# A change to a kernel

A Trainium2 kernel in raw Bass. Each change is traced through the code before it is run; then its result is given, and at the end why.

## The inputs

From the reference program:

~~~python
D_MODEL = 1024
BATCH = 1
SEQ = 1024
DEPTH = 2
MIX_WIDTH = D_MODEL
A_WIDTH = MIX_WIDTH // 2
B_WIDTH = MIX_WIDTH - A_WIDTH
A_HEADS = 4
A_V_HEAD = A_WIDTH // A_HEADS
A_QK_HEAD = A_V_HEAD // 2
B_HEAD = 64
B_Q_HEADS = B_WIDTH // B_HEAD
B_KV_HEADS = 2
B_REP = B_Q_HEADS // B_KV_HEADS
GRID_W = 64
ROPE_THETA = 10000.0
NUM_BUCKETS = 32
MAX_DISTANCE = 128
Q_BLOCK = 128
EPS = 1e-6
SPLIT_SIZES = [A_WIDTH, A_WIDTH, A_WIDTH, A_WIDTH,
               B_WIDTH, B_KV_HEADS * B_HEAD, B_KV_HEADS * B_HEAD, B_WIDTH]
IN_COLS = sum(SPLIT_SIZES)
SPLIT_POINTS = [int(v) for v in np.cumsum(SPLIT_SIZES)[:-1]]
D_MIX = D_MODEL
A_WIDTH_2 = D_MIX // 2
A_GROUPS = 8
A_GDIM = A_WIDTH_2 // A_GROUPS
CHUNK = 128
B_HEADS = 8
HEAD_DIM = (D_MIX - A_WIDTH_2) // B_HEADS
B_WIDTH_2 = B_HEADS * HEAD_DIM
IDX_HEADS = 8
IDX_DIM = HEAD_DIM
TOPK_MAX = 256
LN_EPS = 1e-5
ALPHA = (2.0 * DEPTH) ** 0.25
BETA = (8.0 * DEPTH) ** -0.25
D_IN = sum(SPLITS)
_drawn_inputs = setup_inputs
def setup_inputs(seed=0):
    out = dict(first_inputs(seed))
    for name, value in second_inputs(seed + 1).items():
        if name != "x":
            out[name + "_2"] = value
    return out
def setup_inputs(seed=0):
    import zlib
    import numpy as np
    out = dict(_drawn_inputs(seed))
    spreads = {}
    factors = {'q_norm_g': 8.0,
     'k_norm_g': 8.0,
     'v_norm_g_2': 31.692,
     'v_norm_b_2': 29.407,
     'b_spatial_2': 8.0}
    for name, (base, spread) in spreads.items():
        noise = np.random.default_rng([zlib.crc32(name.encode()), seed]).standard_normal(out[name].shape)
        drawn = base * np.exp(spread * noise) if base else spread * noise
        out[name] = __import__('jax').numpy.asarray(drawn.astype(out[name].dtype))
    for name, factor in factors.items():
        out[name] = (out[name] * factor).astype(out[name].dtype)
    return out
~~~

## The kernel

This version passes the check below. Parts that the changes do not touch are left out, as marked.

~~~python
import math
from contextlib import ExitStack
import numpy as np
import concourse.bass as bass
from concourse import mybir
ALU = mybir.AluOpType
ACT = mybir.ActivationFunctionType
F32 = mybir.dt.float32
F32R = mybir.dt.float32r
I32 = mybir.dt.int32
BF16 = mybir.dt.bfloat16
I16 = mybir.dt.int16
U16 = mybir.dt.uint16
AX = mybir.AxisListType.X
P = 128
BANK = 512
D = 1024
S = 1024
T = S // P
K = D // P
HALF = S // BANK
DEPTH = 2
HD = 64
A_HEADS = 4
# ... lines 25 to 33 left out
EARLY = 2
_named = {}
def unique(name):
    _named[name] = _named.get(name, 0) + 1
    return name if _named[name] == 1 else f"{name}_{_named[name]}"
class Phase:
    stale = []
    def __init__(self, nc, joins=None, continued=False):
        self.nc, self.joins, self.continued = nc, joins, continued
        self.ctx = joins.ctx if joins else ExitStack()
        self.sems = joins.sems if joins else []
# ... lines 45 to 68 left out
class Seam:
    def __init__(self, ph, pv_done, products, o_read, y_done, pairs, mixed, gates, scored, scores, turned, turns, read_last):
        self.ph, self.pv_done, self.products, self.o_read = ph, pv_done, products, o_read
# ... lines 72 to 82 stand in the diff
class IndexSeam:
    def __init__(self, ph, hi_done, lo_done, turned, stacks, sc_done, units, relued, summed, rows, cut):
        self.ph, self.hi_done, self.lo_done, self.turned, self.stacks = ph, hi_done, lo_done, turned, stacks
        self.sc_done, self.units, self.relued, self.summed, self.rows, self.cut = sc_done, units, relued, summed, rows, cut
# ... lines 87 to 96 left out
    def __init__(self, eng, sem):
        self.eng, self.sem, self.n = eng, sem, 0
# ... lines 99 to 103 left out
    rows = S // HD
# ... lines 105 to 110 left out
    ss = np.stack([-s, s], axis=-1).reshape(S, HD)
# ... lines 112 to 129 left out
def build(nc, a, out):
    with ExitStack() as ctx:
        def sb(name, shape, dt=F32, c=ctx):
            return c.enter_context(nc.sbuf_tensor(unique(name), shape, dt))
        ps = ctx.enter_context(nc.psum_tensor("ps", [P, 8, BANK], F32))
        ident = sb("ident", [P, P])
        ones_mean = sb("ones_mean", [P, P])
        nhalf = sb("nhalf", [P, 1])
        env = dict(ps=ps, ident=ident, ones_mean=ones_mean, nhalf=nhalf, sb=sb,
                   xcur=nc.dram_tensor("xcur", [S, D], F32, kind="Internal").ap(),
                   bias_rows=nc.dram_tensor("bias_rows", [A_HEADS, 2 * S], F32, kind="Internal"),
                   bias_tiles=nc.dram_tensor("bias_tiles", [A_HEADS * P, 2 * S - P], F32, kind="Internal").ap(),
                   gates=nc.dram_tensor("gates", [2, 8, P, BANK], F32, kind="Internal").ap(),
# ... lines 143 to 149 left out
        first = ctx.enter_context(ExitStack())
        env["cos_sin"] = sb("cos_sin_t", [P, T, 2, HD], c=first)
        hs = ExitStack()
        hh, hl = both_halves(nc, hs)
        early = early_chunks(nc, a, hs, "w_in", 0, 2048)
# ... lines 155 to 163 left out
def opening_phase(nc, a, env, x_from, gain_cols, hh, hl, early):
# ... lines 165 to 171 left out
    Q = T // 2
    with ExitStack() as c:
        def sb(name, shape, dt=F32):
            return c.enter_context(nc.sbuf_tensor(unique(name), shape, dt))
        onehot = sb("onehot", [NUM_BUCKETS, 2 * S])
        relb = sb("relb", [NUM_BUCKETS, A_HEADS])
        rows = sb("rows", [A_HEADS, 2 * S])
# ... lines 179 to 194 left out
        ss = sb("n_ss", [P, T])
        var = sb("n_var", [P, T])
        rstd = sb("n_rstd", [P, T])
        ps, ident, nhalf = env["ps"], env["ident"], env["nhalf"]
# ... lines 199 to 342 left out
                step(nc.vector.tensor_tensor(env["neg_lam"][:, :], dots[:, :, 1], dots[:, :, 0], ALU.subtract))
# ... lines 344 to 348 left out
class Early:
    def __init__(self, nc, tile, weights, both):
        self.weights, self.tile, self.both, self.begun = weights, tile, both, ()
        self.hi, self.lo = both[:, 0, :, :], both[:, 1, :, :]
        self.more = []
        self.slots = [(tile[:, i, :], nc.alloc_semaphore(unique("early_in"))) for i in range(EARLY)]
# ... lines 355 to 369 left out
    def arrived(self, eng, ch, w_in, size):
        if ch < EARLY:
            eng.wait_ge(self.slots[ch][1], 16)
        elif ch < self.loaded():
# ... lines 374 to 388 stand in the diff
    items = [(bq, 8, 0), (bkv, 2, 1)]
    units = [(t, j) for t in range(T) for j in range(2)]
    def opens(g):
        return K * (g + 1) + R - 1
    SQUARES, POWER = opens(BKV), opens(BKV) + 4
    turns_at = {ch: t for t, ch in enumerate([28, 29, 30, 31, 32, 33, 34, 36])}
    with ExitStack() as c:
        def sb(name, shape, dt=F32):
            return c.enter_context(nc.sbuf_tensor(unique(name), shape, dt))
        raw = early.ring(sb("w_raw", [P, R - EARLY, BANK]), R)
        wh, wl = early.halves(sb("w_hi", [P, R - EARLY, BANK], F32R), sb("w_lo", [P, R - EARLY, BANK], F32R), R)
        SPLIT = early.split()
        th = sb("p_tanh", [P, 2, BANK])
        ada_w = sb("ada_w", [P, 2, BANK])
        ada_acc = sb("ada_acc", [P, 2, BANK])
        tabs = sb("r_tabs", [P, T, 2, 2, HD])
# ... lines 405 to 432 stand in the diff
                    g, k = divmod(ch, K)
                    if ch >= R + SPLIT:
                        sp.wait_ge(lo_done, ch - R + 1 - SPLIT)
                    c0, n = columns[g]
                    if ch >= early.loaded():
                        sp.dma_start(raw(ch)[:, 0:n], a["w_in"][l, k * P:(k + 1) * P, c0:c0 + n]).then_inc(w_in[ch % R], 16)
                    for i, gate in enumerate(gates):
                        if ch == opens(gate) + R:
                            for b in range(8):
                                sp.wait_ge(dve_emptied, dve_base[gate] + b + 1)
                                sp.dma_start(env["gates"][i, b], into[gate][:, b, :]).then_inc(gate_out, 16)
                if l == 0:
                    src = env["bias_rows"].ap()
                    shifted = bass.AP(tensor=src.tensor, offset=P - 1, ap=[[2 * S, A_HEADS], [-1, P], [1, 2 * S - P]])
                    sp.dma_start(env["bias_tiles"].rearrange("(h p) m -> h p m", p=P),
                                 shifted).then_inc(env["bias_ready"], 16)
                sp.wait_ge(gate_out, 16 * 16)
            @ph.block.scalar
            def _(act):
                def split(ch):
                    n = columns[ch // K][1]
                    early.arrived(act, ch, w_in, R)
                    if ch >= R:
# ... lines 456 to 462 stand in the diff
                        if g in gates:
                            u = tanh_base[g] + b
                            act.wait_ge(bank_done, early.made(8 * g + 7, b))
                            if u >= 2:
# ... lines 467 to 475 stand in the diff
                        act.wait_ge(ada_used, u - 1)
# ... lines 477 to 507 left out
            def _(dve):
                step = Steps(dve, own)
                def split(ch):
                    n = columns[ch // K][1]
                    dve.wait_ge(hi_done, ch + 1 - SPLIT)
                    if ch >= R:
                        dve.wait_ge(bank_done, early.made(ch - R, 7))
# ... lines 515 to 521 stand in the diff
                        if g in gates:
                            u = tanh_base[g] + b
# ... lines 524 to 532 stand in the diff
                    dve.wait_ge(ada_in[u % 2], 16 * (u // 2 + 1))
# ... lines 534 to 541 left out
                def tables(j):
                    gain = qk_gain[:, j, :]
# ... lines 544 to 601 left out
            def _(pe):
                for ch in range(C):
# ... lines 604 to 608 left out
                    for b in range(8):
                        if ch < EARLY and b in early.begun:
                            continue
# ... lines 612 to 618 stand in the diff
                            terms = [(w_h[:, f], hh[:, k, tok]), (w_h[:, f], hl[:, k, tok]), (w_l[:, f], hh[:, k, tok])]
                        else:
                            tok = slice(b * P, (b + 1) * P)
                            s_h, s_l = hh[:, k, tok], hl[:, k, tok]
                            o = ps[:, b, 0:n]
                            terms = [(s_h, w_h[:, 0:n]), (s_h, w_l[:, 0:n]), (s_l, w_h[:, 0:n])]
                        for i, (lhs, rhs) in enumerate(terms):
                            mm = nc.tensor.matmul(o, lhs, rhs, start=(k == 0 and i == 0), stop=(k == K - 1 and i == 2))
                        mm.then_inc(bank_done, 1)
def heads_phase(nc, env, tag, groups, queries, group_of, y_of, bias=None, load=(), ahead=(), gating=(), host=None):
    causal = bias is not None
    ps, ident = env["ps"], env["ident"]
    QB, RING, SLOTS, NS = 4, 16, 4, 4
    NP = len(group_of)
    NB, NSB, NG = 2 * T * NP, 4 * NP, len(groups)
    TURN, READ = 8, 13
    def query_tile(g):
        at = g % (2 * T) // 2
# ... lines 637 to 639 left out
    def half_of(n):
        return 1 - n // 2 % 2 if causal else n // 2 % 2
# ... lines 642 to 650 left out
        return sum(keys(g) for g in range(slot))
# ... lines 652 to 662 left out
    START, END = -5, NB + 14
    plan = {g: [] for g in range(START, END + 1)}
    for z, (_, at) in enumerate(stacks):
# ... lines 666 to 671 left out
    order = [e for g in range(START, END + 1) for e in plan[g]]
    number = {e: i for i, e in enumerate(order)}
    rank = {e: i for i, e in enumerate([e for e in order if e[0] == "attn"])}
    moved = {e: i + 1 for i, e in enumerate([e for e in order if e[0] == "stack"])}
    last_tile = [number["attn", n, tiles(n) - 1] + 1 for n in range(NSB)]
    last_rank = [rank["attn", n, tiles(n) - 1] + 1 for n in range(NSB)]
    stack_of = {what: z for z, (what, _) in enumerate(stacks)}
    with ExitStack() as c:
        def sb(name, shape, dt=F32):
            return c.enter_context(nc.sbuf_tensor(unique(tag + name), shape, dt))
# ... lines 682 to 698 stand in the diff
        else:
            key_st = [sb("key_stack", [P, 2, S], F32R) for _ in range(NG)]
            query_st = [sb("query_stack", [P, 2, S], F32R) for _ in range(2)]
            vv = [sb("values", [P, T, P], F32R) for _ in range(NG)]
            ath = sb("attn_t_hi", [P, SLOTS, BANK], F32R)
            atl = sb("attn_t_lo", [P, SLOTS, BANK], F32R)
            o_hi, o_lo = sb("o_hi", [P, BANK]), sb("o_lo", [P, BANK])
# ... lines 706 to 712 left out
        steps = host.steps if host else [lambda eng: iter(())] * 4
        alone = host.alone if host else 0
# ... lines 715 to 717 left out
        def scale_of(z):
            return 1.0 if stacks[z][0][0] == "k" else HD ** -0.5
        def bank(e):
            return 4 + number[e] % (2 if host and number[e] < 4 else 3)
# ... lines 722 to 732 left out
        with Phase(nc, joins=host.ph if host else None, continued=True) as ph:
# ... lines 734 to 757 left out
            def _(act):
                def take(e):
                    act.wait_ge(turned, number[e] + 1)
                    if e[0] == "stack":
# ... lines 762 to 769 left out
                        nc.scalar.activation(stack(z)[:, 0, side * BANK:(side + 1) * BANK], ps[:, bank(e), :], ACT.Copy,
                                             scale=scale_of(z)).then_inc(stk_hi, 1)
                        return
                    kk, lo = rank[e], tile_lo(e[1], e[2])
                    if kk >= SLOTS:
                        act.wait_ge(pv_done, kk - SLOTS + 1)
                    elif host:
                        act.wait_ge(host.pv_done, host.products)
                    nc.scalar.activation(ath[:, kk % SLOTS, lo:], ps[:, bank(e), lo:], ACT.Copy).then_inc(th_done, 1)
                def exponent(g):
                    act.wait_ge(shifted, g + 1)
                    if g >= NS:
                        act.wait_ge(recip, g - NS + 1)
                    nc.scalar.activation(prob(g), prob(g), ACT.Exp, bias=nm[:, g % NS:g % NS + 1], scale=-1.0,
# ... lines 784 to 790 stand in the diff
                                         groups[i][0].unsqueeze(2).broadcast_to([P, T, 2, HD]), ACT.Copy).then_inc(staged, 1)
                before = steps[0](act)
                for _ in range(alone):
                    next(before)
                for g in range(START, END + 1):
# ... lines 796 to 907 left out
            def _(pe):
# ... lines 909 to 976 left out
                before = steps[3](pe)
                for _ in range(2 * alone):
                    next(before)
                for g in range(START, END + 1):
                    next(before, None)
                    next(before, None)
                    for e in plan.get(g - 2, []):
                        product(e)
                    if g % 2 and 0 <= g + 1 < NB:
                        scores(g + 1)
                    for e in plan[g]:
# ... lines 988 to 1009 stand in the diff
        return rank["attn", n, T - 1] + 1
    def due(g, delay):
        n, i = divmod(g - delay, QB)
        return n if i == 0 and 0 <= n < NSB else None
    with ExitStack() as c:
# ... lines 1015 to 1023 stand in the diff
        atl = sb("attn_t_lo", [P, SLOTS, BANK], F32R)
        guest_small = sb("guest_small", [P, 32])
# ... lines 1026 to 1029 left out
        sq4 = sb("o_sums_sq", [P, QB])
        var4 = sb("o_var", [P, QB])
# ... lines 1032 to 1045 stand in the diff
            bias_in, gate_in = ph.sems_of("a_bias_in", 2), ph.sems_of("a_gate_in", A_HEADS)
            def bank(e):
                return 4 + number[e] % 2
            def score_bank(g):
                return 4 if g < 6 and g % 2 else 0
            def scores_of(g, m):
                b = score_bank(g) + 2 * m
                return ps[:, b:b + 2, :].rearrange("p b n -> p (b n)")
            def row0(g):
# ... lines 1055 to 1062 stand in the diff
                    if h >= 2:
                        sp.wait_ge(shifted, 2 * T * (h - 1))
# ... lines 1065 to 1072 stand in the diff
                    what(i)
                for n in range(4, NSB):
                    gate(n)
# ... lines 1076 to 1088 stand in the diff
                    nc.scalar.activation(ath[:, kk % SLOTS, :], ps[:, bank(e), :], ACT.Copy).then_inc(th_done, 1)
                def read_out(n):
                    act.wait_ge(pv_done, multiplied_all(n))
                    if n >= 2:
                        act.wait_ge(y_done, n - 1)
                    nc.scalar.activation(osb[:, n % 2, :], ps[:, 6, :], ACT.Copy, scale=gain).then_inc(o_read, 1)
                    if n >= 1:
                        act.wait_ge(mean_done, n)
                    nc.scalar.activation(osq[:, :], ps[:, 6, :], ACT.Square).then_inc(o_read, 1)
                def exponents(g):
                    for m, row, out in ((0, row0(g), s0[:, g % NS0:g % NS0 + 1]),
# ... lines 1100 to 1103 left out
                        if m == 1 and g >= NS:
                            act.wait_ge(inverted, g - NS + 1)
                        nc.scalar.activation(row, row, ACT.Exp, bias=nm[:, g % NS, m:m + 1], scale=-1.0,
                                             accum_out=out).then_inc(exped, 1)
                for g in range(START, END + 1):
                    for e in plan.get(g - 1, []):
                        take(e)
                    if due(g, 11) is not None:
                        read_out(due(g, 11))
# ... lines 1113 to 1133 stand in the diff
                                            ath[:, kk % SLOTS, :].bitcast(F32), ALU.subtract).then_inc(tl_done, 1)
                def shift(g):
                    h, qb = divmod(g, T)
                    if qb == 0:
                        dve.wait_ge(bias_in[h % 2], 16 * (h // 2 + 1))
                    dve.wait_ge(scored, g + 1)
                    bias = bias_t[:, h % 2, (T - 1 - qb) * P:(T - 1 - qb) * P + S]
                    if g >= NS:
                        dve.wait_ge(exped, 2 * (g - NS + 1))
# ... lines 1143 to 1174 left out
                for g in range(START, END + 3):
# ... lines 1176 to 1181 left out
                    if due(g, 15) is not None:
                        scale_out(due(g, 15))
# ... lines 1184 to 1193 stand in the diff
                    pool.wait_ge(ratio_done, g + 1)
                    nc.gpsimd.tensor_scalar(row1(g), row1(g), ratio[:, g % NS:g % NS + 1], 1.0, ALU.mult,
                                            ALU.mult).then_inc(scaled, 1)
                    pool.wait_ge(scaled, g + 1)
                    nc.gpsimd.tensor_tensor(row0(g), row0(g), row1(g), ALU.add).then_inc(combined, 1)
                def root(n):
# ... lines 1200 to 1205 left out
                    for i in range(QB):
                        ins = nc.gpsimd.tensor_scalar(dg[:, i * P:(i + 1) * P], ident[:, :], var4[:, i:i + 1], 1.0,
# ... lines 1208 to 1219 stand in the diff
                    if due(g, 13) is not None:
                        root(due(g, 13))
                    if due(g, 15) is not None:
                        gate(due(g, 15))
                    yield
# ... lines 1225 to 1273 stand in the diff
                    for e in range(HALF):
                        k_cols = slice(e * BANK, (e + 1) * BANK)
# ... lines 1276 to 1283 stand in the diff
                    if n >= 1:
                        pe.wait_ge(o_scaled, n)
                    for i in range(QB):
                        mm = nc.tensor.matmul(ps[:, 7, i:i + 1], osq[:, i * P:(i + 1) * P], env["ones_mean"][:, 0:1],
                                              start=True, stop=True)
                    mm.then_inc(mean_done, 1)
# ... lines 1290 to 1293 left out
                for g in range(START, END + 3):
# ... lines 1295 to 1302 left out
                    yield
                    for e in plan.get(g, []):
# ... lines 1305 to 1311 stand in the diff
    ps, ident = env["ps"], env["ident"]
    rms = post[0] == "rms"
# ... lines 1314 to 1318 left out
    xt, yt, nt = late[0:4], late[4:6], late[6:8]
    with ExitStack() as c:
        def sb(name, shape, dt=F32):
            return c.enter_context(nc.sbuf_tensor(unique(name), shape, dt))
        wh = sb("o_w_hi", [P, K, D], F32R)
        wl = sb("o_w_lo", [P, K, D], F32R)
        ss = sb("o_ss", [P, 2, T])
        st = sb("o_st", [P, 2, 2, 2, 6])
        mv = sb("o_mv", [P, 2, T, 2])
        rstd = sb("o_rstd", [P, 2, T])
# ... lines 1329 to 1343 left out
            first_hi, first_lo = ph.sem("first_hi"), ph.sem("first_lo")
# ... lines 1345 to 1675 left out
def both_halves(nc, c):
    hh = c.enter_context(nc.sbuf_tensor(unique("hh"), [P, K, S], F32R, side="right"))
    hl = c.enter_context(nc.sbuf_tensor(unique("hl"), [P, K, S], F32R, side="right"))
# ... lines 1679 to 1683 left out
def opening_rows(nc, c, w_out):
    tile = c.enter_context(nc.sbuf_tensor(unique("o_raw"), [P, 2, D], F32, side="right"))
    return [(tile[:, i, :], w_out(i), nc.alloc_semaphore(unique("opened"))) for i in range(2)]
def first_layer(nc, a, env, l, hs, hh, hl, early, x_from, x_to):
    following = ExitStack()
# ... lines 1689 to 1705 stand in the diff
        rs = ExitStack()
        opening = opening_rows(nc, rs, w_out)
        seam = heads_phase(nc, env, "b_", [(bkv[:, :, i * HD:(i + 1) * HD], bkv[:, :, P + i * HD:P + (i + 1) * HD])
                                    for i in range(2)],
                    lambda p: bq[:, :, p * P:(p + 1) * P], [0, 0, 1, 1],
# ... lines 1711 to 1714 left out
        qs.close()
        if l == DEPTH - 1:
            scale, shift, centred = env["mod_cols"][:, 0, 1, :], env["mod_cols"][:, 0, 0, :], True
        else:
            scale, shift, centred = env["g_cols"][:, l + 1, :], None, False
# ... lines 1720 to 1726 stand in the diff
                      opened=[(tile, sem) for tile, _, sem in opening], early=early,
                      mod=0 if l == DEPTH - 1 else None, seam=seam)
    return following, hh, hl, early
def index_project_phase(nc, a, env, l, hh, hl, q_idx, kv, k_wide, v, v_mean, v_var, early):
    ps = env["ps"]
    R = 4
    Q_IDX, V, KEYS = range(3)
    columns = [[(2688, 512)], [(512, 512)], [(2048, 2 * HD), (3144, 2 * HD)]]
    width = [sum(n for _, n in parts) for parts in columns]
    into = {Q_IDX: [q_idx], V: [v], KEYS: [kv, k_wide]}
# ... lines 1737 to 1742 left out
    with ExitStack() as c:
        def sb(name, shape, dt=F32):
            return c.enter_context(nc.sbuf_tensor(unique(name), shape, dt))
# ... lines 1746 to 1873 left out
    ps, rope2 = env["ps"], env["rope2"]
    R = 3
    Q, GATE_B, GATE_A, U = range(4)
    columns = [1536, 2176, 1024, 0]
# ... lines 1878 to 1892 left out
        def sb(name, shape, dt=F32):
            return c.enter_context(nc.sbuf_tensor(unique(name), shape, dt))
# ... lines 1895 to 1898 left out
        kept = sb("select_kept", [P, 4])
# ... lines 1900 to 2198 left out
    ps, ident = env["ps"], env["ident"]
# ... lines 2200 to 2203 left out
        def sb(name, shape, dt=F32):
            return c.enter_context(nc.sbuf_tensor(unique(name), shape, dt))
# ... lines 2206 to 2211 left out
        rows = [(qb, 2 * p + m) for qb, p in units for m in range(2)]
        def stack(z, e):
            return k_st[:, e, :] if z == 0 else q_st[:, 2 * (z - 1) + e, :]
        def scale_of(z):
            return HD ** -0.5 if z else 1.0
# ... lines 2217 to 2314 left out
        def sb(name, shape, dt=F32, c=outer):
            return c.enter_context(nc.sbuf_tensor(unique(name), shape, dt))
# ... lines 2317 to 2358 left out
        hh, hl = both_halves(nc, following)
        early = None if last else early_chunks(nc, a, following, "w_in_2", l + 1, 2688)
        spare = sb("closing_rows", [P, 7, D])
        cols = env["mod_cols"][:, min(l + 1, DEPTH - 1), :, :]
# ... lines 2363 to 2401 left out
~~~

## The check

Each version is built for the chip and then run in the instruction-level simulator with its race detector on. The run must end, and the outputs must be finite and agree with the reference within bounds. A version can fail by a data race, a semaphore race, a deadlock, NaN or inf, wrong values, a read of memory that it has not written, or a refusal by the build. The simulator fills memory that was never written with NaN and refuses most reads of bytes that still belong to an earlier tile. The race detector takes semaphore waits and drains, with what follows from them, as order. Queue order serves between TensorE's matmuls and transposes, except in the row-tile case below; on another engine it does not order a compute instruction's write after an earlier compute instruction's read, whatever the distance. It also counts as data races, when nothing orders them, two engines on one PSUM bank and 32-partition quadrant, reads included; two matmuls from different row tiles of one tiling mode into one bank and quadrant; and two Pool instructions in which different Q7 cores both read or both write the same 16 partitions, the cores being counted from each operand's start partition. A wait on an engine's compute instruction covers its earlier compute instructions. Most reads of SBUF or PSUM bytes last written under another tensor's name are refused, padding included.

## Change 1, to the kernel above

~~~diff
--- before.py
+++ after.py
@@ -72,11 +72,11 @@
         self.scored, self.scores, self.turned, self.turns, self.read_last = scored, scores, turned, turns, read_last
         self.y_done, self.pairs, self.mixed, self.gates = y_done, pairs, mixed, gates
 class Host:
-    def __init__(self, ph, steps, alone, at, av_at, ath, atl, small, guest_lo, v_lo, scored, shifted, combined, turned,
+    def __init__(self, ph, steps, alone, at, av_at, ath, atl, small, guest_lo, two_heads, scored, shifted, combined, turned,
                  tl_done, pv_done, o_read, o_scaled, y_done, turns, products, rows, blocks, guest_rank):
         self.ph, self.steps, self.alone = ph, steps, alone
         self.at, self.av_at, self.ath, self.atl, self.small = at, av_at, ath, atl, small
-        self.guest_lo, self.v_lo, self.scored, self.shifted, self.combined = guest_lo, v_lo, scored, shifted, combined
+        self.guest_lo, self.two_heads, self.scored, self.shifted, self.combined = guest_lo, two_heads, scored, shifted, combined
         self.turned, self.tl_done, self.pv_done, self.o_read = turned, tl_done, pv_done, o_read
         self.o_scaled, self.y_done = o_scaled, y_done
         self.turns, self.products, self.rows, self.blocks, self.guest_rank = turns, products, rows, blocks, guest_rank
@@ -374,15 +374,15 @@
             eng.wait_ge(self.more[ch - EARLY][1], 16)
         else:
             eng.wait_ge(w_in[ch % size], 16 * (ch // size + (0 if ch % size < self.loaded() else 1)))
-def first_project_phase(nc, a, env, l, hh, hl, bq, bkv, aq, ak, av, cos_sin, qk_gain, early):
+def first_project_phase(nc, a, env, l, hh, hl, bq, bkv, aq, ak, first_hi, rows_lo, v_hi, v_lo, cos_sin, qk_gain, early):
     ps = env["ps"]
     R = 4
     BQ, BKV, GATE_A, GATE_B, AV, AQ, AK = range(7)
     columns = [(2048, 512), (2560, 256), (1536, 512), (2816, 512), (1024, 512), (0, 512), (512, 512)]
     G = len(columns)
     C = G * K
-    into = {BQ: bq, BKV: bkv, GATE_A: ak, GATE_B: aq, AV: av, AQ: aq, AK: ak}
-    gates = (GATE_A, GATE_B)
+    into = {BQ: bq, BKV: bkv, GATE_A: ak, GATE_B: aq, AQ: aq, AK: ak}
+    gates, heads_across = (GATE_A, GATE_B), (AQ, AK)
     NH = B_HEADS + 2
     ADA = [(g, k) for g in range(3 * D // BANK) for k in range(K)]
     ADA_FROM = 4
@@ -405,28 +405,41 @@
         sq = sb("r_sq", [P, 2, BANK])
         t1 = sb("r_t1", [P, BANK])
         t2 = sb("r_t2", [P, BANK])
+        sb("first_room", [P, 2, S])
         ss = sb("r_ss", [P, T, NH])
-        rstd = sb("r_rstd", [P, T, NH])
-        def kept(g, b):
-            return b + 1 if g in gates else b // 2 + 1
+        rstd = ss
+        def halved(g, b):
+            return g == AV or g in heads_across and b < HALF
+        def by_act(g, b):
+            return halved(g, b) or g not in gates and b % 2 == 0
+        def by_dve(g, b):
+            return halved(g, b) or g in gates or b % 2 == 1
         act_base, dve_base, tanh_base = {}, {}, {}
         na = nd = nt = 0
         for g in range(G):
             act_base[g], dve_base[g], tanh_base[g] = na, nd, nt
-            if g in gates:
-                nd, nt = nd + 8, nt + 8
-            else:
-                na, nd = na + 4, nd + 4
+            na, nd = na + sum(by_act(g, b) for b in range(8)), nd + sum(by_dve(g, b) for b in range(8))
+            nt += 8 if g in gates else 0
         with Phase(nc) as ph:
             w_in, ada_in = ph.sems_of("w_in", R), ph.sems_of("ada_in", 2)
             (hi_done, lo_done, bank_done, act_emptied, dve_emptied, tanh_done, gate_out, ada_used, ada_out, squared,
              summed, powed, own) = [ph.sem(n) for n in (
                  "hi_done", "lo_done", "bank_done", "act_emptied", "dve_emptied", "tanh_done", "gate_out", "ada_used",
                  "ada_out", "squared", "summed", "powed", "own")]
+            def act_count(g, b):
+                return act_base[g] + sum(by_act(g, i) for i in range(b + 1))
+            def dve_count(g, b):
+                return dve_base[g] + sum(by_dve(g, i) for i in range(b + 1))
             def emptied_at(g, b):
-                if g in gates or b % 2:
-                    return dve_emptied, dve_base[g] + (b + 1 if g in gates else b // 2 + 1)
-                return act_emptied, act_base[g] + b // 2 + 1
+                return (dve_emptied, dve_count(g, b)) if by_dve(g, b) else (act_emptied, act_count(g, b))
+            def scale_of(g):
+                return HD ** -0.5 if g == AQ else 1.0
+            def bank_of(g, b):
+                return ps[:, b, :].rearrange("p (h c) -> p h c", c=P) if g == AV else ps[:, b, 0:columns[g][1]]
+            def upper_half(g, b):
+                return v_hi[:, :, b, :] if g == AV else first_hi[:, g - AQ, b * BANK:(b + 1) * BANK]
+            def lower_half(g, b):
+                return v_lo[:, :, b, :] if g == AV else rows_lo[g - AQ][:, b, :]
             @ph.sync
             def _(sp):
                 for ch in range(C):
@@ -456,7 +469,6 @@
                         act.wait_ge(bank_done, early.made(ch - R, 7))
                     nc.scalar.activation(wh(ch)[:, 0:n], raw(ch)[:, 0:n], ACT.Copy).then_inc(hi_done, 1)
                 def empty(g):
-                    n = columns[g][1]
                     if g == AQ:
                         act.wait_ge(gate_out, 16 * 16)
                     for b in range(8):
@@ -467,9 +479,10 @@
                                 before = gates[0] if u - 2 < 8 else gates[1]
                                 act.wait_ge(dve_emptied, dve_base[before] + (u - 2) % 8 + 1)
                             nc.scalar.activation(th[:, u % 2, :], ps[:, b, :], ACT.Tanh, scale=0.5).then_inc(tanh_done, 1)
-                        elif b % 2 == 0:
+                        elif by_act(g, b):
                             act.wait_ge(bank_done, early.made(8 * g + 7, b))
-                            nc.scalar.activation(into[g][:, b, :], ps[:, b, 0:n], ACT.Copy).then_inc(act_emptied, 1)
+                            nc.scalar.activation(upper_half(g, b) if halved(g, b) else into[g][:, b, :], bank_of(g, b),
+                                                 ACT.Copy, scale=scale_of(g)).then_inc(act_emptied, 1)
                 def fetch(u):
                     g, k = ADA[u]
                     if u >= 2:
@@ -515,7 +528,6 @@
                     nc.vector.tensor_tensor(wl(ch)[:, 0:n], raw(ch)[:, 0:n], wh(ch)[:, 0:n].bitcast(F32),
                                             ALU.subtract).then_inc(lo_done, 1)
                 def empty(g):
-                    n = columns[g][1]
                     if g == AQ:
                         dve.wait_ge(gate_out, 16 * 16)
                     for b in range(8):
@@ -524,9 +536,18 @@
                             dve.wait_ge(tanh_done, u + 1)
                             nc.vector.scalar_tensor_tensor(into[g][:, b, :], th[:, u % 2, :], 1.0, ps[:, b, :], ALU.add,
                                                            ALU.mult).then_inc(dve_emptied, 1)
-                        elif b % 2:
+                        elif halved(g, b):
+                            dve.wait_ge(act_emptied, act_count(g, b))
+                            nc.vector.scalar_tensor_tensor(lower_half(g, b), bank_of(g, b), scale_of(g),
+                                                           upper_half(g, b).bitcast(F32), ALU.mult,
+                                                           ALU.subtract).then_inc(dve_emptied, 1)
+                        elif by_dve(g, b):
                             dve.wait_ge(bank_done, early.made(8 * g + 7, b))
-                            nc.vector.tensor_copy(into[g][:, b, :], ps[:, b, 0:n]).then_inc(dve_emptied, 1)
+                            if g == AQ:
+                                ins = nc.vector.tensor_scalar(into[g][:, b, :], bank_of(g, b), scale_of(g), None, ALU.mult)
+                            else:
+                                ins = nc.vector.tensor_copy(into[g][:, b, :], bank_of(g, b))
+                            ins.then_inc(dve_emptied, 1)
                 def weigh(u):
                     g, k = ADA[u]
                     acc, by = ada_acc[:, g % 2, :], env["cond"][:, k:k + 1]
@@ -612,7 +633,7 @@
                         if k == 0 and g >= 1:
                             sem, value = emptied_at(g - 1, b)
                             pe.wait_ge(sem, value)
-                        if g in gates:
+                        if g in gates or g in heads_across:
                             f = slice((b // 2) * P, (b // 2 + 1) * P)
                             tok = slice((b % 2) * BANK, (b % 2 + 1) * BANK)
                             o = ps[:, b, :]
@@ -682,17 +703,17 @@
         def at_host(name, shape, offset, dt=F32):
             return nc.alloc_sbuf_tensor_at(unique(tag + name), shape, dt, offset=offset)
         if host:
-            nat, slots, biases, rows = host.at, host.at + 16 * S, host.at + 32 * S, host.at + 48 * S
-            keys_at, queries_at = (host.av_at + 4 * S, slots), (biases, slots + 8 * S)
-            values_at, stage_at = (host.av_at + 12 * S, rows), (host.av_at, rows + 4 * S)
-            row_at = ([nat + 4 * S * i for i in range(4)] + [biases + 8 * S] + [rows + 4 * S * (10 + i) for i in range(3)]
+            odd_hi, biases, v_hi, even_hi, rows = [host.at + o * S for o in (0, 8, 24, 40, 48)]
+            keys_at, queries_at = (host.av_at, host.av_at + 8 * S), (biases, v_hi + 8 * S)
+            values_at, stage_at = (v_hi + 4 * S, rows), (v_hi, rows + 4 * S)
+            row_at = ([odd_hi, odd_hi + 4 * S, even_hi, even_hi + 4 * S] + [biases + 8 * S, biases + 12 * S] + [rows + 4 * S * (11 + i) for i in range(2)]
                       + [rows + 4 * S * (2 + i) for i in range(8)])
             key_st = [at_host("key_stack", [P, 2, S], o, F32R) for o in keys_at]
             query_st = [at_host("query_stack", [P, 2, S], o, F32R) for o in queries_at]
             vv = [at_host("values", [P, T, P], o, F32R) for o in values_at]
             stg = [at_host("stage", [P, T, 2 * HD], o) for o in stage_at]
             pr = [at_host("prob", [P, S], o)[:, :] for o in row_at]
-            o_hi, o_lo = [at_host(name, [P, BANK], biases + o * S) for name, o in (("o_hi", 12), ("o_lo", 14))]
+            o_hi, o_lo = [at_host(name, [P, BANK], rows + o * S) for name, o in (("o_hi", 40), ("o_lo", 42))]
             ath, atl = host.ath, host.atl
             small = host.small
             zero, nm, sums, rr = small[:, 0:1], small[:, 8:8 + NS], small[:, 16:16 + NS], small[:, 24:24 + NS]
@@ -784,7 +805,7 @@
                                          accum_out=sums[:, g % NS:g % NS + 1]).then_inc(exped, 1)
                 def stage(i):
                     if host and i == 0:
-                        act.wait_ge(host.v_lo, A_HEADS)
+                        act.wait_ge(host.pv_done, host.two_heads)
                     elif host:
                         act.wait_ge(host.turned, host.turns)
                     nc.scalar.activation(stg[i][:, :, :].rearrange("p t (two d) -> p t two d", two=2),
@@ -988,22 +1009,20 @@
                         turn(e)
         return Seam(ph, pv_done, len(rank), o_read, y_done, NP, mixed, len(gating), scored, NB // 2, turned, len(order),
                     lambda act: close(act, NSB - 1))
-def diff_phase(nc, env, aq, ak, av, av_at, gate_tiles, neg_lam, gain, first):
+def diff_phase(nc, env, aq, ak, even_hi, rows_of_lo, v_hi, v_lo, av_at, gate_tiles, neg_lam, gain, first):
     ps, ident = env["ps"], env["ident"]
     QB, ROWS0, ROWS1, SLOTS, NS, NS0 = 4, 10, 3, 4, 4, 16
     NB, NSB = T * A_HEADS, 2 * A_HEADS
-    START, END = -2, NB + 13
+    START, END = 0, NB + 13
     GUEST = NB - 4
+    Q_HI, K_HI, Q_LO, K_LO = 2, 4, 4, 6
     plan = {g: [] for g in range(START, END + 1)}
-    for h in range(A_HEADS):
-        plan[T * h - 1 if h else START] += [("nat", h, w, e) for w in range(2) for e in range(HALF)]
     for n in range(NSB):
         for j in range(T):
             plan[QB * n + 6 + j // 2].append(("attn", n, j))
     order = [e for g in range(START, END + 1) for e in plan[g]]
     number = {e: i for i, e in enumerate(order)}
-    rank = {e: i for i, e in enumerate([e for e in order if e[0] == "attn"])}
-    part = {e: i for i, e in enumerate([e for e in order if e[0] == "nat"])}
+    rank = number
     def turned_all(n):
         return number["attn", n, T - 1] + 1
     def multiplied_all(n):
@@ -1015,9 +1034,10 @@
         def sb(name, shape, dt=F32):
             return c.enter_context(nc.sbuf_tensor(unique("a_" + name), shape, dt))
         at = -(-nc.sbuf_base // 32) * 32
-        nat = sb("rows", [P, 2, 2, S], F32R)
-        vv = sb("values", [P, 2, 2, T, P], F32R)
+        odd_hi = sb("odd_hi", [P, 2, S], F32R)
         bias_t = sb("bias", [P, 2, 2 * S])
+        sb("values_room", [P, A_HEADS, T, P])
+        sb("even_room", [P, 2, S])
         p0 = sb("prob0", [P, ROWS0, S])
         p1 = sb("prob1", [P, ROWS1, S])
         ath = sb("attn_t_hi", [P, SLOTS, BANK], F32R)
@@ -1032,14 +1052,19 @@
         osb = sb("o_gained", [P, 2, BANK])
         osq = sb("o_sq", [P, BANK])
         dg = sb("o_diag", [P, BANK])
-        def gate_at(n):
-            h, half = divmod(n, 2)
-            return ak[:, QB * half:QB * (half + 1), h * P:(h + 1) * P]
+        def row_hi(h, w):
+            return (odd_hi if h % 2 else even_hi)[:, w, :]
+        def row_of(h, w):
+            return (ak if w else aq)[:, HALF * h:HALF * (h + 1), :].rearrange("p e n -> p (e n)")
+        def row_lo(h, w):
+            return rows_of_lo[w][:, HALF * h:HALF * (h + 1), :].rearrange("p e n -> p (e n)")
+        def half_of(h, w, low):
+            return row_lo(h, w) if low else row_hi(h, w)
         with Phase(nc, continued=True) as ph:
-            (nat_hi, nat_lo, v_hi, v_lo, turned, scored, shifted, exped, inverted, ratio_done, scaled, combined,
+            (rows_hi, rows_lo, turned, scored, shifted, exped, inverted, ratio_done, scaled, combined,
              th_done, tl_done, pv_done, o_read, mean_done, sq4_done, var_done, pow_done, diag_done, spread, o_scaled,
              y_done) = [ph.sem("a_" + n) for n in (
-                 "nat_hi", "nat_lo", "v_hi", "v_lo", "turned", "scored", "shifted", "exped", "inverted", "ratio_done",
+                 "rows_hi", "rows_lo", "turned", "scored", "shifted", "exped", "inverted", "ratio_done",
                  "scaled", "combined", "th_done", "tl_done", "pv_done", "o_read", "mean_done", "sq4_done", "var_done",
                  "pow_done", "diag_done", "spread", "o_scaled", "y_done")]
             guest_lo = ph.sem("b_stk_lo")
@@ -1055,8 +1080,6 @@
                 return p0[:, g % ROWS0, :]
             def row1(g):
                 return p1[:, g % ROWS1, :]
-            def scale_of(w):
-                return 1.0 if w else HD ** -0.5
             @ph.sync
             def _(sp):
                 def bias(h):
@@ -1065,8 +1088,8 @@
                     sp.dma_start(bias_t[:, h % 2, 0:2 * S - P],
                                  env["bias_tiles"][h * P:(h + 1) * P, :]).then_inc(bias_in[h % 2], 16)
                 def gate(n):
-                    sp.wait_ge(turned, number["nat", n // 2, 1, HALF - 1] + 1)
-                    sp.dma_start(gate_at(n), gate_tiles[n].rearrange("p (t c) -> p t c", c=P)).then_inc(gate_in[n // 2], 16)
+                    sp.wait_ge(scored, T * (n // 2 + 1))
+                    sp.dma_start(ak[:, n, :], gate_tiles[n]).then_inc(gate_in[n // 2], 16)
                 if first:
                     sp.wait_ge(env["bias_ready"], 16)
                 for what, i in ((bias, 0), (bias, 1), (gate, 0), (gate, 1), (bias, 2), (gate, 2), (gate, 3), (bias, 3)):
@@ -1076,13 +1099,6 @@
             def scalar_steps(act):
                 def take(e):
                     act.wait_ge(turned, number[e] + 1)
-                    if e[0] == "nat":
-                        _, h, w, half = e
-                        if h >= 1:
-                            act.wait_ge(scored, T * h)
-                        nc.scalar.activation(nat[:, w, 0, half * BANK:(half + 1) * BANK], ps[:, bank(e), :], ACT.Copy,
-                                             scale=scale_of(w)).then_inc(nat_hi, 1)
-                        return
                     kk = rank[e]
                     if kk >= SLOTS:
                         act.wait_ge(pv_done, kk - SLOTS + 1)
@@ -1113,21 +1129,14 @@
                     if 1 <= g <= NB:
                         exponents(g - 1)
                     h, i = divmod(g, T)
-                    if i == 1 and 0 <= h < A_HEADS:
-                        if h >= 2:
-                            act.wait_ge(pv_done, multiplied_all(2 * (h - 2) + 1))
-                        nc.scalar.activation(vv[:, h % 2, 0, :, :], av[:, :, h * P:(h + 1) * P], ACT.Copy).then_inc(v_hi, 1)
+                    if i in (Q_HI, K_HI) and h + 1 < A_HEADS:
+                        w = int(i == K_HI)
+                        if h >= 1:
+                            act.wait_ge(scored, T * h)
+                        nc.scalar.activation(row_hi(h + 1, w), row_of(h + 1, w), ACT.Copy).then_inc(rows_hi, 1)
                     yield
             def vector_steps(dve):
                 def take(e):
-                    if e[0] == "nat":
-                        _, h, w, half = e
-                        cols = slice(half * BANK, (half + 1) * BANK)
-                        dve.wait_ge(nat_hi, part[e] + 1)
-                        nc.vector.scalar_tensor_tensor(nat[:, w, 1, cols], ps[:, bank(e), :], scale_of(w),
-                                                       nat[:, w, 0, cols].bitcast(F32), ALU.mult,
-                                                       ALU.subtract).then_inc(nat_lo, 1)
-                        return
                     kk = rank[e]
                     dve.wait_ge(th_done, kk + 1)
                     nc.vector.tensor_tensor(atl[:, kk % SLOTS, :], ps[:, bank(e), :],
@@ -1184,10 +1193,11 @@
                     if 0 <= g < NB:
                         shift(g)
                     h, i = divmod(g, T)
-                    if i == 2 and 0 <= h < A_HEADS:
-                        dve.wait_ge(v_hi, h + 1)
-                        nc.vector.tensor_tensor(vv[:, h % 2, 1, :, :], av[:, :, h * P:(h + 1) * P],
-                                                vv[:, h % 2, 0, :, :].bitcast(F32), ALU.subtract).then_inc(v_lo, 1)
+                    if i in (Q_LO, K_LO) and h + 1 < A_HEADS:
+                        w = int(i == K_LO)
+                        dve.wait_ge(rows_hi, 2 * h + w + 1)
+                        nc.vector.tensor_tensor(row_lo(h + 1, w), row_of(h + 1, w), row_hi(h + 1, w).bitcast(F32),
+                                                ALU.subtract).then_inc(rows_lo, 1)
                     yield
             def gpsimd_steps(pool):
                 def combine(g):
@@ -1208,12 +1218,9 @@
                                                       ALU.mult, ALU.mult)
                     ins.then_inc(diag_done, 1)
                 def gate(n):
-                    h, s = divmod(n, 2)
                     pool.wait_ge(o_scaled, n + 1)
-                    pool.wait_ge(gate_in[h], 32)
-                    y = aq[:, QB * s:QB * (s + 1), h * P:(h + 1) * P]
-                    nc.gpsimd.tensor_tensor(y, osb[:, n % 2, :].rearrange("p (t c) -> p t c", c=P),
-                                            gate_at(n), ALU.mult).then_inc(y_done, 1)
+                    pool.wait_ge(gate_in[n // 2], 32)
+                    nc.gpsimd.tensor_tensor(aq[:, n, :], osb[:, n % 2, :], ak[:, n, :], ALU.mult).then_inc(y_done, 1)
                 for g in range(START, END + 3):
                     if 2 <= g < NB + 2:
                         combine(g - 2)
@@ -1225,49 +1232,35 @@
             def tensor_steps(pe):
                 def turn(e):
                     i = number[e]
-                    since = e[0] == "attn" and QB * e[1] + 6 + e[2] // 2 - GUEST
-                    if e == ("attn", 0, 0):
+                    _, n, j = e
+                    since = QB * n + 6 + j // 2 - GUEST
+                    if i == 0:
                         pe.wait_ge(shifted, 12)
-                    if e[0] == "attn" and 1 <= since <= 2:
+                    if 1 <= since <= 2:
                         pe.wait_ge(guest_lo, 2 * since - 1 + i % 2)
                     elif i >= 2:
-                        before = order[i - 2]
-                        if before[0] == "nat":
-                            pe.wait_ge(nat_lo, part[before] + 1)
-                        else:
-                            pe.wait_ge(tl_done, rank[before] + 1)
-                    if e[0] == "nat":
-                        _, h, w, half = e
-                        for i in range(QB):
-                            mm = nc.tensor.transpose(ps[:, bank(e), i * P:(i + 1) * P],
-                                                     (ak if w else aq)[:, QB * half + i, h * P:(h + 1) * P], ident[:, :])
-                    else:
-                        _, n, j = e
-                        if j == 0:
-                            pe.wait_ge(combined, QB * (n + 1))
-                        for i in range(QB):
-                            mm = nc.tensor.transpose(ps[:, bank(e), i * P:(i + 1) * P],
-                                                     p0[:, (QB * n + i) % ROWS0, j * P:(j + 1) * P], ident[:, :])
+                        pe.wait_ge(tl_done, i - 1)
+                    if j == 0:
+                        pe.wait_ge(combined, QB * (n + 1))
+                    for i in range(QB):
+                        mm = nc.tensor.transpose(ps[:, bank(e), i * P:(i + 1) * P],
+                                                 p0[:, (QB * n + i) % ROWS0, j * P:(j + 1) * P], ident[:, :])
                     mm.then_inc(turned, 1)
                 def product(e):
-                    if e[0] == "nat":
-                        return
                     _, n, j = e
                     kk, h = rank[e], n // 2
                     pe.wait_ge(tl_done, kk + 1)
-                    if n % 2 == 0 and j == 0:
-                        pe.wait_ge(v_lo, h + 1)
                     if j == 0 and n >= 1:
                         pe.wait_ge(o_read, 2 * n)
-                    v_h, v_l = vv[:, h % 2, 0, j, :], vv[:, h % 2, 1, j, :]
+                    v_h, v_l = v_hi[:, h, j, :], v_lo[:, h, j, :]
                     p_h, p_l = ath[:, kk % SLOTS, :], atl[:, kk % SLOTS, :]
                     nc.tensor.matmul(ps[:, 6, :], v_h, p_h, start=(j == 0), stop=False)
                     nc.tensor.matmul(ps[:, 6, :], v_h, p_l, start=False, stop=False)
                     nc.tensor.matmul(ps[:, 6, :], v_l, p_h, start=False, stop=(j == T - 1)).then_inc(pv_done, 1)
                 def scores(g):
                     h, qb = divmod(g, T)
-                    if qb == 0:
-                        pe.wait_ge(nat_lo, 4 * (h + 1))
+                    if qb == 0 and h >= 1:
+                        pe.wait_ge(rows_lo, 2 * h)
                     if g >= 2:
                         pe.wait_ge(shifted, 2 * g if g > 6 else 2 * (g - 1))
                     q_cols = slice(qb * P, (qb + 1) * P)
@@ -1276,8 +1269,8 @@
                         for i, (q, k) in enumerate([(0, 0), (0, 1), (1, 0)]):
                             for m in range(2):
                                 rows = slice(m * HD, (m + 1) * HD)
-                                mm = nc.tensor.matmul(ps[:, score_bank(g) + 2 * m + e, :], nat[rows, 0, q, q_cols],
-                                                      nat[rows, 1, k, k_cols], start=(i == 0), stop=(i == 2))
+                                mm = nc.tensor.matmul(ps[:, score_bank(g) + 2 * m + e, :], half_of(h, 0, q)[rows, q_cols],
+                                                      half_of(h, 1, k)[rows, k_cols], start=(i == 0), stop=(i == 2))
                     mm.then_inc(scored, 1)
                 def mean(n):
                     pe.wait_ge(o_read, 2 * n + 2)
@@ -1305,7 +1298,7 @@
                         turn(e)
                     yield
         return Host(ph, (scalar_steps, vector_steps, gpsimd_steps, tensor_steps), GUEST - START, at, av_at, ath, atl,
-                    guest_small, guest_lo, v_lo, scored, shifted, combined, turned, tl_done, pv_done, o_read, o_scaled,
+                    guest_small, guest_lo, multiplied_all(3), scored, shifted, combined, turned, tl_done, pv_done, o_read, o_scaled,
                     y_done, len(order), len(rank), NB, NSB,
                     rank["attn", (GUEST - 6) // QB, (GUEST - 6) % QB * 2])
 def closing_phase(nc, a, env, source, w_out, x_from, x_to, hh, hl, late, free, post, following, opened, early, mod, seam):
@@ -1689,17 +1682,24 @@
     with ExitStack() as outer:
         def sb(name, shape, dt=F32, c=outer):
             return c.enter_context(nc.sbuf_tensor(unique(name), shape, dt))
+        aq_at = -(-nc.sbuf_base // 32) * 32
         aq = sb("aq", [P, T, 512])
         bq = sb("bq", [P, T, 512])
         bkv = sb("bkv", [P, T, 256])
+        ak_at = -(-nc.sbuf_base // 32) * 32
         ak = sb("ak", [P, T, 512])
+        rows_lo = [nc.alloc_sbuf_tensor_at(unique(name), [P, T, 512], F32R, offset=at)
+                   for name, at in (("queries_lo", aq_at), ("keys_lo", ak_at))]
         y_b = ak[:, :, :].rearrange("p (n two) c -> p n (two c)", two=2)
         qs = ExitStack()
         av_at = -(-nc.sbuf_base // 32) * 32
-        av = sb("av", [P, T, 512], c=qs)
-        first_project_phase(nc, a, env, l, hh, hl, bq, bkv, aq, ak, av, env["cos_sin"], env["qk_gain"][:, l], early)
+        v_lo = sb("values_lo", [P, A_HEADS, T, P], F32R, c=qs)
+        work_at = -(-nc.sbuf_base // 32) * 32
+        v_hi = nc.alloc_sbuf_tensor_at(unique("values_hi"), [P, A_HEADS, T, P], F32R, offset=work_at + 24 * S)
+        even_hi = nc.alloc_sbuf_tensor_at(unique("even_hi"), [P, 2, S], F32R, offset=work_at + 40 * S)
+        first_project_phase(nc, a, env, l, hh, hl, bq, bkv, aq, ak, even_hi, rows_lo, v_hi, v_lo, env["cos_sin"], env["qk_gain"][:, l], early)
         hs.close()
-        host = diff_phase(nc, env, aq, ak, av, av_at, [env["gates"][0, n] for n in range(2 * A_HEADS)],
+        host = diff_phase(nc, env, aq, ak, even_hi, rows_lo, v_hi, v_lo, av_at, [env["gates"][0, n] for n in range(2 * A_HEADS)],
                           env["neg_lam"][:, l:l + 1], env["g_sub"][:, l:l + 1], l == 0)
         def w_out(k):
             return a["w_out"][l, k * P:(k + 1) * P, :]
@@ -1720,7 +1720,7 @@
         hh, hl = both_halves(nc, following)
         early = early_chunks(nc, a, following, *(("w_in", l + 1, 2048) if l < DEPTH - 1 else ("w_in_2", 0, 2688)))
         closing_phase(nc, a, env,
-                      lambda k: aq[:, :, k * P:(k + 1) * P] if k < 4 else y_b[:, k - 4, :].rearrange("p (t c) -> p t c", c=P),
+                      lambda k: aq[:, 2 * k:2 * k + 2, :].rearrange("p n (t c) -> p (n t) c", c=P) if k < 4 else y_b[:, k - 4, :].rearrange("p (t c) -> p t c", c=P),
                       w_out, x_from, x_to, hh, hl,
                       late=rows_of_1024(aq, ak), free=rows_of_1024(bq, bkv),
                       post=("rms", row(a["post_norm_g"][l])), following=(scale, shift, centred),
~~~

### Trace

1. Hunks in order.
   - Host: `v_lo` becomes `two_heads`.
   - `first_project_phase` header: `av` gives way to `first_hi, rows_lo, v_hi, v_lo`.
   - Its tiles: adds `first_room`, sets `rstd = ss`, adds counts `by_act`/`by_dve`.
   - ACT and DVE `empty`: halves and scaling of AV, AQ, AK.
   - PE: AQ and AK computed features-across.
   - `heads_phase`: guest offsets and the stage wait.
   - `diff_phase`: no "nat" transposes, START -2 to 0, `rows_hi`/`rows_lo`, gate layout.
   - `first_layer`: four aliases placed by offset, and a new closing view.

2. Addresses in project, in units of S bytes (1024) from `work_at`. raw, w_hi, w_lo are each [P,2,512] f32 = 4, giving 0-12. th 12-16, ada_w 16-20, ada_acc 20-24. tabs 8*2*2*64*4 B = 8, giving 24-32. sq 32-36, t1 36-38, t2 38-40, `first_room` 40-48. `values_hi` is 24-40 and `even_hi` 40-48. So `even_hi` covers only the unused room, while `values_hi` covers exactly tabs, sq, t1, t2. `ss` lies above 48.

3. Can ACT write `values_hi` while DVE still rotates with tabs? `turns_at` ends at ch 36. ACT's AV copy waits `early.made(39, b)`, a matmul that needs w_lo of chunk 39, which DVE splits after ch 36. A wait on an engine's compute instruction covers its earlier compute instructions, so the rotations are finished. Squares start at opens(BKV) = 19. The rope body is left out.

4. Counts. AV: act 8, dve 8. AQ: `by_act` for b = 0,1,2,4,6 is 5; `by_dve` for 0,1,3,5,7 is 5. Bank 2 is freed by `act_base+3`; banks 0 and 1 by DVE after `dve.wait_ge(act_emptied, act_count(g, b))`. ACT and DVE therefore read one bank in sequence, and PE reuses it after DVE. Gates keep 8 per group, so SP's `dve_base[gate] + b + 1` still holds. `into` lacks AV, but `halved` is true for every AV bank.

5. Operands. `bank_of(AV, b)` is [128,4,128] and `v_hi[:, :, b, :]` is [128,4,128]. The DVE subtraction has one PSUM input and one SBUF input, within the Trainium skill's PSUM page limit of one PSUM tensor input. `tensor_scalar(..., scale, None, ALU.mult)` is a single-op form with no operand out of place.

6. Layout. For AQ and AK, bank b holds head b//2, token half b%2; for AQ, HD**-0.5 is applied once on evacuation, for halved and plain banks alike. `row_of(h, w)` joins rows 2h and 2h+1, which is [128 features, 1024 tokens], as the removed transposes gave. The later `ACT.Copy` has no scale, so no double scaling.

7. Names. `queries_lo` and `keys_lo` alias aq and ak. Head 0's low halves are written by project under the lo names. Heads 1-3 are read as aq/ak by ACT and DVE, then DVE writes the lo name in place after `rows_hi`. Head 1: ACT at g=2 and 4, DVE waits 1 and 2 at g=4 and 6; `scores(8)` waits rows_lo 2. Head 2: `even_hi` rewritten after scored 8, DVE waits 3 and 4, `scores(16)` waits 4. Head 3: `odd_hi` rewritten after scored 16, and `scores(24)` waits 6.

8. Can `scores(8)` block what feeds it? Shift(7) already precedes it through shifted 16, and DVE issues its g=6 subtraction before shift(7). No cycle.

9. Does START = 0 lose `scores(0)`? The emission lines are left out, but they precede the turns in the iteration. Before the change, head 1's nat turns were issued at g=7, and `scores(8)` needed them, so `scores(8)` could not come before g=8. `scores(0)` at g=0 fits. ACT, DVE and Pool likewise start work at g≥0. `alone` becomes 28, so the guest still meets host g=28.

10. Turns. Bank 4+i%2; `tl_done >= i-1` names tile i-2. The first waits shifted 12, covering the odd blocks below 6 in banks 4-7. The guest rank is 5*8+4 = 44, and parity is unchanged since the 16 removed nats were even in number.

11. Gates. SP writes `ak[:, n, :]` after scored 8*(n//2+1), so keys_lo of that head are read out. Pool writes `aq[:, n, :]` after gate_in 32, whose DMAs waited for those scores; queries_lo are done too. For n=0 that is scored 8, for n=7 scored 32. Closing reads `aq[:, 2k:2k+2]` as [P,8,128] under aq, the name Pool wrote.

12. Guest offsets from `at`. odd_hi 0-8, bias 8-24, v_hi 24-40, even_hi 40-48, p0 48-88, p1 88-100. stage0 24-28 and values0 28-32 cover heads 0 and 1 of v_hi; key_stack0 covers v_lo of the same heads. `two_heads` = multiplied_all(3) = 32 finishes exactly those, around g=22, before 28. The sixteen prob rows are disjoint: 0-8, 40-48, 16-24, 92-100, 56-88. o_hi and o_lo take 88-92.

13. Is o_hi safe over p1 row 0, last used by block 30? PE waits combined 32 before turn (7,0) at host g=34. The guest's first finished product is issued later, so a write after it follows Pool's last read. Prob row 5 on bias slot 1 needs host shift 30 finished; guest scores reuse its score banks, and their wait lines are left out. Rows 6 and 7 come at guest g≥6, after the same turn.

14. Does key_stack1, now over v_lo of heads 2 and 3, need host product 64? Formerly head 2's 48 sufficed. ACT's first guest attn tile has `act.wait_ge(host.pv_done, host.products)`. Group 1 is needed only at block 32, and stage(1) needs all host turns. Its exact plan line is left out, but query_stack1 lay over head 3 before and needed the same 64, and is used from block 16.

15. Space. Diff keeps 48 units below p0. Project gains 8 units less 320 B. The total cannot be formed from printed lines. The Trainium skill's SBUF page gives about 208 KiB.

16. Forecast: every traced chain closes. The riskiest new access is ACT's write of `values_hi` over tabs and scratch, closed by the wait on chunk 39's bank_done. Remaining doubt is key_stack1's hidden plan and the space total. A pass is expected.

Verdict before the run: it passes the check (chance of passing: 77 in 100).

### Result

The version passed the check. It also gave the right result on a Trainium2 chip.

## Why change 1 passed

A near version read memory that it had not written, or went out of bounds:

~~~text
RuntimeError: Attempt to read data for sbuf tensor a_even_hi (id: 68) accessed memory that's potentially conflicting with
  - first_hi (line 397, 
~~~

From that version to this one (the hunks that bear on the fault; 3 others are left out):

~~~diff
--- before.py
+++ after.py
@@ -375,5 +375,5 @@
         else:
             eng.wait_ge(w_in[ch % size], 16 * (ch // size + (0 if ch % size < self.loaded() else 1)))
-def first_project_phase(nc, a, env, l, hh, hl, bq, bkv, aq, ak, rows_lo, v_lo, cos_sin, qk_gain, early):
+def first_project_phase(nc, a, env, l, hh, hl, bq, bkv, aq, ak, first_hi, rows_lo, v_hi, v_lo, cos_sin, qk_gain, early):
     ps = env["ps"]
     R = 4
@@ -407,8 +406,7 @@
         t1 = sb("r_t1", [P, BANK])
         t2 = sb("r_t2", [P, BANK])
-        first_hi = sb("first_hi", [P, 2, S], F32R)
+        sb("first_room", [P, 2, S])
         ss = sb("r_ss", [P, T, NH])
         rstd = ss
-        v_hi = nc.alloc_sbuf_tensor_at(unique("values_hi"), [P, A_HEADS, T, P], F32R, offset=at + 24 * S)
         def halved(g, b):
             return g == AV or g in heads_across and b < HALF
@@ -1012,5 +1010,5 @@
         return Seam(ph, pv_done, len(rank), o_read, y_done, NP, mixed, len(gating), scored, NB // 2, turned, len(order),
                     lambda act: close(act, NSB - 1))
-def diff_phase(nc, env, aq, ak, rows_of_lo, v_lo, av_at, gate_tiles, neg_lam, gain, first):
+def diff_phase(nc, env, aq, ak, even_hi, rows_of_lo, v_hi, v_lo, av_at, gate_tiles, neg_lam, gain, first):
     ps, ident = env["ps"], env["ident"]
     QB, ROWS0, ROWS1, SLOTS, NS, NS0 = 4, 10, 3, 4, 4, 16
@@ -1039,6 +1037,6 @@
         odd_hi = sb("odd_hi", [P, 2, S], F32R)
         bias_t = sb("bias", [P, 2, 2 * S])
-        v_hi = sb("values_hi", [P, A_HEADS, T, P], F32R)
-        even_hi = sb("even_hi", [P, 2, S], F32R)
+        sb("values_room", [P, A_HEADS, T, P])
+        sb("even_room", [P, 2, S])
         p0 = sb("prob0", [P, ROWS0, S])
         p1 = sb("prob1", [P, ROWS1, S])
@@ -1697,7 +1695,10 @@
         av_at = -(-nc.sbuf_base // 32) * 32
         v_lo = sb("values_lo", [P, A_HEADS, T, P], F32R, c=qs)
-        first_project_phase(nc, a, env, l, hh, hl, bq, bkv, aq, ak, rows_lo, v_lo, env["cos_sin"], env["qk_gain"][:, l], early)
+        work_at = -(-nc.sbuf_base // 32) * 32
+        v_hi = nc.alloc_sbuf_tensor_at(unique("values_hi"), [P, A_HEADS, T, P], F32R, offset=work_at + 24 * S)
+        even_hi = nc.alloc_sbuf_tensor_at(unique("even_hi"), [P, 2, S], F32R, offset=work_at + 40 * S)
+        first_project_phase(nc, a, env, l, hh, hl, bq, bkv, aq, ak, even_hi, rows_lo, v_hi, v_lo, env["cos_sin"], env["qk_gain"][:, l], early)
         hs.close()
-        host = diff_phase(nc, env, aq, ak, rows_lo, v_lo, av_at, [env["gates"][0, n] for n in range(2 * A_HEADS)],
+        host = diff_phase(nc, env, aq, ak, even_hi, rows_lo, v_hi, v_lo, av_at, [env["gates"][0, n] for n in range(2 * A_HEADS)],
                           env["neg_lam"][:, l:l + 1], env["g_sub"][:, l:l + 1], l == 0)
         def w_out(k):
~~~

The easiest place to break was the handover of the halves that the projection writes and the differential phase reads. `values_hi` and `even_hi` are now allocated once in `first_layer`, at `work_at + 24 * S` and `work_at + 40 * S`, and the same handles go into `first_project_phase` (as `v_hi` and `first_hi`) and `diff_phase`. The writes through `upper_half` and the reads through `half_of` (for `even_hi`) and in `product` (for `values_hi`) therefore use one name for each tile. `first_room`, `values_room` and `even_room` only hold space and are never written.

The near version made `first_hi` in the projection and a second tensor, `sb("even_hi", ...)`, in the next phase. Both fall at 40·S to 48·S, so the bytes were right, but their last writer was another tensor; the message names `a_even_hi` and `first_hi`. The rule is the check's own: most reads of bytes last written under another tensor's name are refused. `values_hi` was split the same way, so it would likely be refused too (not run). No chip run of the near version is given.

Over the projection's own scratch, `values_hi` is kept safe by `early.made(8 * g + 7, b)`, chunk 39 for AV, provided the left-out rotations end by the last listed chunk, 36. The printed waits order the differential phase's row and gate reuse by `scored`, `rows_hi` and `gate_in`, and its bias reuse by `shifted`; the guest's waits over the bias slots are left out.

The trace in hindsight. Steps 2 and 7 come nearest to what decided it: step 2 places `even_hi` over "only the unused room", and step 7 follows names for the low halves. Neither states that the high halves are written and read through one handle, the point on which the near version failed; step 16 names scratch reuse as the main risk instead. Step 3 rests on the left-out rope body, step 9 on left-out emission lines, steps 13 and 14 on left-out guest waits and plan. The pass settles the open doubts about the space total and `key_stack1` for this build.

To carry over. When a tile is written in one phase and read in a later one at a fixed offset, check that both phases hold the same tensor handle, since most reads under one name of bytes last written under another are refused by this check, even at equal addresses.
